# A change to a kernel

A Trainium2 kernel in raw Bass. Each change is traced through the code before it is run; then its result is given, and at the end why.

## The inputs

From the reference program:

~~~python
D_MODEL = 1024
BATCH = 1
SEQ = 1024
DEPTH = 1
GRID_W = 64
CTX_LEN = 256
D_MIX = D_MODEL
HG_WIDTH = D_MIX // 2
HG_HEAD_DIM = 128
HG_HEADS = HG_WIDTH // HG_HEAD_DIM
HG_EXPAND = 128
HG_KDIM = HG_HEADS * HG_EXPAND
POOL_WIDTH = D_MIX - HG_WIDTH
POOL_WINDOWS = (2, 4, 8, 16)
POOL_GROUP = POOL_WIDTH // len(POOL_WINDOWS)
IN_COLS = 2 * HG_KDIM + HG_KDIM + 2 * HG_WIDTH + POOL_WIDTH
CHUNK = 64
N_EXPERTS = 32
TOP_K = 4
D_FF = D_MODEL
SWIGLU_LIMIT = 7.0
SWIGLU_ALPHA = 1.702
MOE_BLOCK = 128
EPS = 1e-6
kernel_name = "hybrid_hgrn2_pool_moe_dit_block"
_drawn_inputs = setup_inputs
def setup_inputs(seed: int = 0) -> dict:
    key = jax.random.key(seed)
    ks = jax.random.split(key, 26)
    L, D, E, F = DEPTH, D_MODEL, N_EXPERTS, D_FF
    nrm = lambda k, s, sc: jax.random.normal(k, s, jnp.float32) * sc
    return {
        "x": nrm(ks[0], (BATCH, SEQ, D), 1.0),
        "c": nrm(ks[1], (BATCH, D), 1.0),
        "ctx": nrm(ks[2], (BATCH, CTX_LEN, D), 1.0),
        "c_ctx": nrm(ks[3], (D,), 1.0),
        "w_ada": nrm(ks[4], (L, D, 6 * D), 0.5 / math.sqrt(D)),
        "b_ada": nrm(ks[5], (L, 6 * D), 0.02),
        "g_pre_mix": 1.0 + nrm(ks[6], (L, D), 0.02),
        "g_post_mix": 1.0 + nrm(ks[7], (L, D), 0.02),
        "g_pre_ffn": 1.0 + nrm(ks[8], (L, D), 0.02),
        "g_post_ffn": 1.0 + nrm(ks[9], (L, D), 0.02),
        "w_in": nrm(ks[10], (L, D, IN_COLS), 1.0 / math.sqrt(D)),
        "w_out": nrm(ks[11], (L, D_MIX, D), 1.0 / math.sqrt(D_MIX)),
        "hgrn_lb_logits": nrm(ks[12], (L + 1, 2, HG_KDIM), 0.1),
        "hgrn_norm": 1.0 + nrm(ks[13], (L, HG_WIDTH), 0.02),
        "pool_w": nrm(ks[14], (L, len(POOL_WINDOWS), POOL_GROUP, POOL_GROUP), 1.0 / math.sqrt(POOL_GROUP)),
        "pool_scale": 1.0 + nrm(ks[15], (L, POOL_WIDTH), 0.1),
        "w_router": nrm(ks[16], (L, D, E), 1.0 / math.sqrt(D)),
        "b_router": nrm(ks[17], (L, E), 0.01),
        "w_gate": nrm(ks[18], (L, E, D, F), 1.0 / math.sqrt(D)),
        "b_gate": nrm(ks[19], (L, E, F), 0.01),
        "w_up": nrm(ks[20], (L, E, D, F), 1.0 / math.sqrt(D)),
        "b_up": nrm(ks[21], (L, E, F), 0.01),
        "w_down": nrm(ks[22], (L, E, F, D), 1.0 / math.sqrt(F)),
        "b_down": nrm(ks[23], (L, E, D), 0.01),
    }
def setup_inputs(seed=0):
    import zlib
    import numpy as np
    out = dict(_drawn_inputs(seed))
    spreads = {}
    factors = {'ctx': 6.955,
     'c_ctx': 8.0,
     'g_pre_mix': 3.838,
     'g_post_mix': 3.349,
     'g_post_ffn': 8.0,
     'hgrn_lb_logits': 8.0,
     'hgrn_norm': 5.713,
     'b_router': 3.001,
     'b_gate': 8.0,
     'b_up': 8.0,
     'b_down': 8.0}
    for name, (base, spread) in spreads.items():
        noise = np.random.default_rng([zlib.crc32(name.encode()), seed]).standard_normal(out[name].shape)
        drawn = base * np.exp(spread * noise) if base else spread * noise
        out[name] = __import__('jax').numpy.asarray(drawn.astype(out[name].dtype))
    for name, factor in factors.items():
        out[name] = (out[name] * factor).astype(out[name].dtype)
    return out
~~~

## The kernel

This version passes the check below. Parts that the changes do not touch are left out, as marked.

~~~python
import itertools
from contextlib import ExitStack
import concourse.bass as bass
from concourse import mybir
ALU = mybir.AluOpType
ACT = mybir.ActivationFunctionType
AX_X = mybir.AxisListType.X
F32 = mybir.dt.float32
BF16 = mybir.dt.bfloat16
U32 = mybir.dt.uint32
I32 = mybir.dt.int32
P = 128
# ... lines 13 to 21 left out
BLOCK = 128
GROUP = 32
GROUPS = BLOCK // GROUP
def hybrid_block_kernel(nc, x, c, ctx_tok, c_ctx, w_ada, b_ada, g_pre_mix, g_post_mix, g_pre_ffn,
                        g_post_ffn, w_in, w_out, lb_logits, hgrn_norm, pool_w, pool_scale, w_router,
                        b_router, w_gate, b_gate, w_up, b_up, w_down, b_down, out):
    SEQ, D = x.shape[1], x.shape[2]
    CTX = ctx_tok.shape[1]
    KT = D // P
    TL, TC = SEQ // P, CTX // P
    NT, TOK = TL + TC, SEQ + CTX
    HG = hgrn_norm.shape[1]
    HEADS = HG // P
    NE = w_router.shape[2]
    GRID_H = SEQ // GRID_W
    NG = len(WINDOWS)
    HALF, QUARTER = D // 2, D // 4
    ITEMS = NE + TOP_K * SEQ // BLOCK - 1
    NTAB = ITEMS + 5
    NCOL = NE * SEQ // GROUP
    QW = 256
    NQ = D // QW
    with ExitStack() as st:
        def sem(name):
            return st.enter_context(nc.semaphore(name))
        def region(lo, hi):
            at = [16512 + int(lo * KIB)]
            def take(name, *shape, dt=F32, parts=P):
                n = 2 if dt == BF16 else 4
                for s in shape:
                    n *= s
                t = nc.alloc_sbuf_tensor_at(name, [parts, *shape], dt, offset=at[0])
                at[0] += (n + 31) // 32 * 32
                assert at[0] <= 16512 + hi * KIB, name
# ... lines 56 to 67 stand in the diff
        box = [region(48, 56)("box0", 2048), region(132, 140)("box1", 2048)]
        r = region(141, 165)
        ring = [r(f"w_ring{s}", KT, QW) for s in range(3)]
        r = region(108, 140)
        ring += [r(f"w_first{s}", KT, QW) for s in range(4)]
        r = region(165, 189)
        ring += [r(f"w_first{s}", KT, QW) for s in range(4, 7)]
        diag_t = region(141, 149)("diag_t", 2 * KT, P)
        r = region(64, 108)
        x_all, junk = r("x_all", NT, D), r("junk", D)
        r = region(72, 108)
        Q2 = r("q_dirs", 2, SEQ)
# ... lines 80 to 82 left out
        q_s, o_tok = r("q_sig", SEQ), r("o_tok", TL, P)
        r = region(108, 132)
# ... lines 85 to 87 left out
        q_raw = r("q_raw", SEQ)
        r = region(165, 191)
        states = [r("s_fwd", TL + 1, P), r("s_bwd", TL + 1, P)]
        k_mix = r("k_mix", SEQ)
        kT_sb = [k_mix[:, 0:512], k_mix[:, 512:1024]]
        att, v_tok, sig_g = r("att", TL, P), r("v_tok", NT, P), r("sig_g", TL, P)
        pw_sb = region(191, 193)("pw_sb", NG, P)
        wo_sb = region(0, 32)("w_out", KT, D)
        x1 = region(108, 140)("x1", TL, D)
        r = region(141, 165)
        hx2T = [r("hx2T0", KT, P), r("hx2T1", KT, P)]
        xn_t = [r("xn0", D), r("xn1", D)]
        gain = [None, r("gain_ffn", D)]
        gain[0] = r("gain_mix", D)
        bias_rows = region(185, 187)("bias_rows", 2, QUARTER)
        biasT = region(191, 193)("bias_t", 2 * KT, NE)
        wide_t = region(177, 181)("wide_t", D)
        b_dn = region(173, 177)("b_dn", D, parts=NE)
        wT = region(161, 165)("wT", TL, P, parts=NE)
        r = region(149, 157)
        y0_sb = [r(f"y0_{b}", HALF) for b in range(4)]
# ... lines 109 to 114 stand in the diff
        int_last, int_n = r("int_last", NE, dt=I32), r("int_n", 8, dt=I32)
        tab_v, tab_c, tab_q = r("tab_v", NTAB), r("tab_c", NTAB), r("tab_q", NTAB)
        cnt, end_e, is_it = r("cnt", NE), r("end_e", NE), r("is_it", NE)
        by_e = r("by_e", 3, NE)
        of_it, tab_it, first_it = r("of_it", 3), r("tab_it", 3), r("first_it", 2)
        tab_diag = r("tab_diag", 3, NTAB)
        r = region(165, 173)
# ... lines 122 to 125 left out
        r = region(187, 189)
        top_v, top_f = r("top_v", TL, 8), r("top_f", TL, TOP_K)
        top_i, w_sum = r("top_i", TL, 8, dt=U32), r("w_sum", TL)
        w_route = r("w_route", TL, TOP_K)
        w_j = r("w_j", TOP_K, NE)
        r = region(189, 191)
        many, of_e = r("many", NE, TL), r("of_e", 3, NE)
        slot_at, slot_row = r("slot_at", TL, TOP_K, dt=U32), r("slot_row", TL, TOP_K, 2, dt=I32)
        mask_f, pos_f = r("mask_f", NE), r("pos_f", TOP_K)
        r = region(0, 64)
        w_gu = r("w_gu_e", 2, KT, D)
        w_dn = region(72, 104)("w_down_e", KT, D)
        y_all = region(0, 32)("y_all", TL, D)
# ... lines 139 to 145 stand in the diff
        r = region(189, 191)
        cnt_l, cnt_t = r("cnt_l", GRID_W), r("cnt_t", GRID_W)
        r = region(193, 206.84375)
        masks = r("masks", LEVELS, P)
        ident, ones, vecT = r("ident", P), r("ones", P), r("vecT", 120)
# ... lines 151 to 154 left out
        ssq, rs_v, rs_s, rs_t, rstd = (r(n, 40) for n in ("ssq", "rs_v", "rs_s", "rs_t", "rstd"))
        wr_sb, br_sb = r("wr_sb", KT, NE), r("br_sb", NE, parts=1)
        cnt_c, cnt_r = r("cnt_c", NG, GRID_W), r("cnt_r", NG, GRID_H)
        iota_e, upper_bf, ones_bf = r("iota_e", NE), r("upper_bf", P, dt=BF16), r("ones_bf", P, dt=BF16)
        upper_f = r("upper_f", P)
# ... lines 160 to 167 stand in the diff
        V_BADA, V_GPM, V_GQM, V_GPF, V_GQF, V_C, V_CC = 0, 48, 56, 64, 72, 80, 88
        V_NORM, V_SCALE, V_LB = 96, 100, 104
        chunks, units, homes = [], [], []
        def chunk(parts, new_units, home):
            for u in new_units:
# ... lines 173 to 292 left out
        vec_in, x_in, misc_in = sem("vec_in"), [sem(f"x_in{k}") for k in range(3)], sem("misc_in")
        ring_in = [sem(f"ring_in{s}") for s in range(len(ring))]
        consts, passed = sem("consts"), sem("passed")
        pool_chain, dve_chain, act_chain = sem("pool_chain"), sem("dve_chain"), sem("act_chain")
        vec_psum, vec_sb, cond_sig, cond_ready, lb_ready = (
            sem(n) for n in ("vec_psum", "vec_sb", "cond_sig", "cond_ready", "lb_ready"))
        lb_diff = sem("lb_diff")
        ada_psum, mod_ready = sem("ada_psum"), sem("mod_ready")
        sq_done, var_ready, root_ready = sem("sq_done"), sem("var_ready"), sem("root_ready")
        xn_ready = sem("xn_ready")
        xt0_psum, xt0_act, xt0_dve = sem("xt0_psum"), sem("xt0_act"), sem("xt0_dve")
        hx_act, hx_dve = sem("hx_act"), sem("hx_dve")
        proj_psum, proj_evac = sem("proj_psum"), sem("proj_evac")
        qk_ready, mix_keys, lev_psum, lev_put = (sem(n) for n in ("qk_ready", "mix_keys", "lev_psum", "lev_put"))
        diag_psum, diag_put = sem("diag_psum"), sem("diag_put")
        kT_psum, kT_ready, u_psum, state_ready = sem("kT_psum"), sem("kT_ready"), sem("u_psum"), sem("state_ready")
        o_psum, o_ready = sem("o_psum"), sem("o_ready")
        box_used = sem("box_used")
        gated = sem("gated")
        wo_in, x1_in, brow_in = sem("wo_in"), sem("x1_in"), sem("brow_in")
        diag_ready, fm_ready, zeros_set = sem("diag_ready"), sem("fm_ready"), sem("zeros_set")
        yx_psum, yx_used, xn2_ready, xt2_psum, xt2_ready = (
            sem(n) for n in ("yx_psum", "yx_used", "xn2_ready", "xt2_psum", "xt2_ready"))
        xn2_out, y_in = [sem(f"xn2_out{k}") for k in range(2)], [sem(f"y_in{t}") for t in range(TL)]
        logit_psum = sem("logit_psum")
        top_diff, top_exp, mask_ready, cum_ready, pos_psum = (
            sem(n) for n in ("top_diff", "top_exp", "mask_ready", "cum_ready", "pos_psum"))
        diag_tab, tab_psum, tables, logit_read = (sem(n) for n in ("diag_tab", "tab_psum", "tables", "logit_read"))
# ... lines 321 to 327 stand in the diff
        w_full_ready, wT_psum, wT_ready, y0_psum, y0_ready = (
            sem(n) for n in ("w_full_ready", "wT_psum", "wT_ready", "y0_psum", "y0_ready"))
        b_dn_in, y0_out = sem("b_dn_in"), [sem(f"y0_out{b}") for b in range(len(y0_sb))]
        y_added = sem("y_added")
        fin_sq, fin_scaled, fin_dve, fin_pool, out_done = (
            sem(n) for n in ("fin_sq", "fin_scaled", "fin_dve", "fin_pool", "out_done"))
        Y_ZERO = 1
# ... lines 335 to 344 left out
        def item_expert(eng, m):
            if isinstance(m, int) and m == 0:
                return 0
            return eng.value_load(int_e[0:1, bass.ds(m, 1)], min_val=0, max_val=NE - 1)
        def item_size(eng, m):
            return eng.value_load(int_v[0:1, bass.ds(m, 1)], min_val=0, max_val=GROUPS - 1)
        def item_column(eng, m):
            return eng.value_load(int_c[0:1, bass.ds(m, 1)], min_val=0, max_val=NCOL - GROUPS)
        def item_pair(eng, m):
            return eng.value_load(int_q[0:1, bass.ds(m, 1)], min_val=0, max_val=16 * NE + 15)
        def last_item_of(eng, e):
            return eng.value_load(int_last[0:1, bass.ds(e, 1)], min_val=0, max_val=ITEMS - 1)
        def rows_of(w, e, k):
            return w[bass.ds(e, 1), :, k, :].rearrange("o p n -> p (o n)")
        def apart(eng):
            eng.sem_inc(passed, 1)
# ... lines 361 to 366 left out
        def _(sp):
            def ring_load(n):
                at = 0
                for w, col, width in chunks[n][0]:
                    sp.dma_start(ring[homes[n]][:, :, at:at + width],
                                 cols(w)[:, :, col:col + width]).then_inc(ring_in[homes[n]], 16)
                    at += width
            for k, (t0, nt, _) in enumerate(XPARTS):
                src = x[0] if t0 < TL else ctx_tok[0]
                lo = t0 % TL * P
                sp.dma_start(x_all[:, t0:t0 + nt, :], src[lo:lo + nt * P, :].rearrange("(t p) d -> p t d", p=P)
# ... lines 378 to 382 left out
            for n in range(KT):
                sp.dma_start(wr_sb[n % 4 * GROUP:(n % 4 + 1) * GROUP, n // 4:KT:2, :],
                             w_router[0, n * P:(n + 1) * P, :].rearrange("(q f) e -> f q e", f=GROUP)
                             ).then_inc(misc_in, 16)
            sp.dma_start(br_sb[:], b_router).then_inc(misc_in, 16)
            sp.wait_ge(consts, 3)
            sp.dma_start(pw_sb[:], pool_w[0].rearrange("g c d -> c g d")).then_inc(misc_in, 16)
            for n in range(KT + 2, len(chunks)):
                chunk_is_used(sp, chunk_before(n))
                ring_load(n)
            sp.wait_ge(proj_psum, last_hx)
            for k in range(KT):
                sp.dma_start(wo_sb[:, k, :], w_out[0, k * P:(k + 1) * P, :]).then_inc(wo_in, 16)
            sp.wait_ge(qk_ready, 16 * (HEADS - 1) + 2)
            sp.wait_ge(diag_psum, 2 * HEADS)
            sp.wait_ge(box_used, NG)
            sp.dma_start(x1[:], x[0].rearrange("(t p) d -> p t d", p=P)).then_inc(x1_in, 16)
            sp.wait_ge(o_psum, 2 * HEADS)
            for m, b in enumerate((b_gate, b_up)):
                rows = b[0].rearrange("e (b j f) -> j e b f", j=4, f=GROUP)
                for j in range(4):
                    sp.dma_start(bias_rows[j * NE:(j + 1) * NE, m, :].rearrange("e (b f) -> e b f", f=GROUP),
                                 rows[j]).then_inc(brow_in, 16)
            sp.wait_ge(gated, 2 * HEADS)
            for k in range(KT):
                sp.dma_start(w_dn[:, k, :], W_DOWN[0, :, k, :]).then_inc(dn_in[k], 16)
            for t in range(TL):
                sp.wait_ge(xn2_ready, t + 1)
                sp.dma_start(xn_dram[t * P:(t + 1) * P, :], xn_t[t % 2][:]).then_inc(xn2_out[t % 2], 16)
            sp.wait_ge(yx_psum, TL)
            sp.dma_start(b_dn[:], b_down[0]).then_inc(b_dn_in, 16)
            for k in range(KT):
                sp.dma_start(w_gu[:, 0, k, :], W_GATE[0, :, k, :]).then_inc(gu_in[k], 16)
                sp.dma_start(w_gu[:, 1, k, :], W_UP[0, :, k, :]).then_inc(gu_in[k], 16)
            sp.wait_ge(slots_put, 16 * TL * TOP_K)
            for j in range(4):
                sp.dma_start(slot_tab[j * GROUP:(j + 1) * GROUP].rearrange("i c v -> i (c v)"), slot_rows
                             ).then_inc(slots_in, 16)
            sp.wait_ge(tables, 1)
            n_last = last_item(sp)
            with sp.Fori(0, NE - 1) as e:
                last = last_item_of(sp, e)
                for k in range(KT):
# ... lines 426 to 432 stand in the diff
                if t in FIN_POOL:
                    sp.wait_ge(fin_pool, FIN_POOL.index(t) + 1)
                else:
                    sp.wait_ge(fin_dve, sum(u not in FIN_POOL for u in range(t + 1)))
                sp.dma_start(out[0, t * P:(t + 1) * P, :], x1[:, t, :]).then_inc(out_done, 16)
            sp.wait_ge(out_done, 16 * TL)
        @block.gpsimd
        def _(pool):
            count = [0]
            def link(ins):
                count[0] += 1
                ins.then_inc(pool_chain, 1)
                pool.wait_ge(pool_chain, count[0])
            G = nc.gpsimd
            G.memset(box[0][:], 0.0).then_inc(zeros_set, 1)
            link(G.memset(ident[:], 0.0))
            G.affine_select(out=ident[:], in_=ident[:], compare_op=ALU.not_equal, fill=1.0, base=0,
                            pattern=[[-1, P]], channel_multiplier=1).then_inc(consts, 1)
            link(G.memset(row_sel[:], 0.0))
            for s in range(2):
                for j in range(4):
                    link(G.affine_select(out=row_sel[:, s:s + 1], in_=row_sel[:, s:s + 1], compare_op=ALU.not_equal,
                                         fill=1.0, base=-(32 * j + s), pattern=[[0, 1]], channel_multiplier=1))
            pool.sem_inc(consts, 1)
            link(G.memset(ones[:], 1.0))
            link(G.memset(masks[:], 1.0))
            for lv in range(LEVELS):
# ... lines 460 to 462 left out
                for d in range(2):
                    lo = h * d
                    link(G.affine_select(out=m[:, :, 1 - d, :], in_=m[:, :, 1 - d, :], compare_op=ALU.is_ge, fill=0.0,
                                         base=-lo, pattern=[[-2 * h, nb], [0, h]], channel_multiplier=1))
                    link(G.affine_select(out=m[:, :, 1 - d, :], in_=m[:, :, 1 - d, :], compare_op=ALU.is_ge, fill=0.0,
                                         base=lo + h - 1, pattern=[[2 * h, nb], [0, h]], channel_multiplier=-1))
            link(G.memset(upper_f[:], 1.0))
            link(G.affine_select(out=upper_f[:], in_=upper_f[:], compare_op=ALU.is_gt, fill=0.0, base=0,
                                 pattern=[[1, P]], channel_multiplier=-1))
            G.tensor_copy(upper_bf[:], upper_f[:])
            link(G.tensor_copy(ones_bf[:], ones[:]))
            for n, tabl in ((GRID_W, cnt_c), (GRID_H, cnt_r)):
                link(G.iota(cnt_t[:, 0:n], pattern=[[1, n]], base=0, channel_multiplier=0,
                            allow_small_or_imprecise_dtypes=True))
                for g, w in enumerate(WINDOWS):
                    link(G.tensor_scalar(tabl[:, g, :], cnt_t[:, 0:n], float(w // 2), float(n), ALU.add, ALU.min))
                    link(G.tensor_scalar(cnt_l[:, 0:n], cnt_t[:, 0:n], float(-(w // 2)), 0.0, ALU.add, ALU.max))
                    link(G.tensor_tensor(tabl[:, g, :], tabl[:, g, :], cnt_l[:, 0:n], ALU.subtract))
            G.iota(iota_e[:], pattern=[[1, NE]], base=0, channel_multiplier=0, allow_small_or_imprecise_dtypes=True)
            G.iota(slot_const[:, :, 0], pattern=[[0, TL]], base=0, channel_multiplier=1,
                   allow_small_or_imprecise_dtypes=True)
            G.iota(slot_const[:, :, 1], pattern=[[P, TL]], base=0, channel_multiplier=0,
# ... lines 485 to 504 stand in the diff
                pool.wait_ge(slots_found, t + 1)
                for j in range(TOP_K):
                    G.indirect_dma_start(slot_dram, bass.IndirectOffsetOnAxis(ap=slot_at[:, t, j:j + 1], axis=0),
                                         slot_row[:, t, j, :], None).then_inc(slots_put, 16)
            def spread_weights(t):
                link(G.tensor_tensor(w_j[:], oh_j[:, t], slot_row[:, t, :, 1:2].bitcast(F32).to_broadcast([P, TOP_K, NE]),
                                     ALU.mult))
                link(G.tensor_tensor(w_j[:, 0:2, :], w_j[:, 0:2, :], w_j[:, 2:4, :], ALU.add))
                G.tensor_tensor(w_full[:, t, :], w_j[:, 0, :], w_j[:, 1, :], ALU.add).then_inc(w_full_ready, 1)
                pool.wait_ge(w_full_ready, t + 1)
            for t in range(TL):
                put_slots(t)
                spread_weights(t)
            for k in range(2):
                pool.wait_ge(xn2_out[k], 16 * TL // 2)
# ... lines 520 to 565 stand in the diff
                G.tensor_tensor(x1[:, t, :], x1[:, t, :], y_all[:, t, :], ALU.add).then_inc(fin_pool, 1)
        @block.scalar
        def _(act):
            A = nc.scalar
            count = [0]
            def link(ins):
                count[0] += 1
                ins.then_inc(act_chain, 1)
                act.wait_ge(act_chain, count[0])
            def root(n, lo, hi):
                act.wait_ge(var_ready, n + 1)
                A.activation(rs_s[:, lo:hi], rs_v[:, lo:hi], ACT.Sqrt).then_inc(root_ready, 1)
# ... lines 578 to 585 left out
            A.activation(sigc[:], vecT[:, V_C:V_C + 2 * KT], ACT.Sigmoid).then_inc(cond_sig, 1)
            act.wait_ge(lb_diff, 1)
            A.activation(lbT[:, 0, :], lbd[:], ACT.Sigmoid)
            A.activation(lbT[:, 1, :], lbd[:], ACT.Sigmoid, scale=-1.0).then_inc(lb_ready, 1)
            def evacuate(us):
                for ui in us:
# ... lines 592 to 594 left out
                    if kind == "a":
# ... lines 596 to 598 left out
                        A.copy(ada_rows[:, ai % 2, :], b[:, 0:QW]).then_inc(proj_evac, 1)
                    elif kind == "v":
# ... lines 601 to 603 left out
                        if t < TL:
                            A.copy(v_tok[:, t, :], b[:, 0:P])
                            A.activation(sig_g[:, t, :], b[:, P:2 * P], ACT.Sigmoid).then_inc(proj_evac, 1)
                        else:
                            A.copy(v_tok[:, t, :], b[:, 0:P]).then_inc(proj_evac, 1)
                    elif kind == "f":
# ... lines 610 to 612 left out
                        lo, hi = ((0, 512), (512, SEQ), (SEQ, TOK))[part]
                        A.activation(sig_f[d][:, lo:hi], b[:, 0:hi - lo], ACT.Sigmoid)
                        A.activation(sig_k[d][:, lo:hi], b[:, 0:hi - lo], ACT.Sigmoid, scale=-1.0
                                     ).then_inc(proj_evac, 1)
                    elif kind == "q":
# ... lines 618 to 620 left out
                        A.activation(q_s[:, part * 512:part * 512 + 512], b, ACT.Sigmoid)
                        A.copy(q_raw[:, part * 512:part * 512 + 512], b).then_inc(proj_evac, 1)
                    elif kind == "u":
                        g, part = a[:2]
                        A.copy(mixT[:, HEADS + g, part * 512:part * 512 + 512], b).then_inc(proj_evac, 1)
                    elif kind == "p":
                        g, half = a[:2]
                        A.activation(mixT[:, HEADS + g, half * 512:half * 512 + 512], b, ACT.Copy,
                                     scale=vecT[:, V_SCALE + g:V_SCALE + g + 1]).then_inc(proj_evac, 1)
                    elif kind == "t":
# ... lines 631 to 633 left out
                        A.activation(mixT[:, h, half * 512:half * 512 + 512], b, ACT.Copy,
                                     scale=vecT[:, V_NORM + h:V_NORM + h + 1]).then_inc(proj_evac, 1)
                    elif kind == "gain":
                        k, half = a[:2]
                        A.copy(gain[k][:, half * HALF:(half + 1) * HALF], b).then_inc(proj_evac, 1)
            def squares(k):
                t0, nt, _ = XPARTS[k]
                act.wait_ge(x_in[k], 16)
                for t in range(t0, t0 + nt):
                    ins = A.activation(junk[:], x_all[:, t, :], ACT.Square, accum_out=ssq[:, t:t + 1])
# ... lines 644 to 647 left out
            def turned(part):
                for g in X_ACT:
# ... lines 650 to 653 left out
                    A.copy(hxT[:, k, t0 * P:(t0 + nt) * P], ps[:, 3 + g % 4, 0:nt * P]).then_inc(xt0_act, 1)
# ... lines 655 to 665 left out
            for g in range(0, len(XGROUPS), 2):
                k, t0, nt, s = XGROUPS[g]
                cs = slice(t0 * P, (t0 + nt) * P)
                A.activation(hxT[:, k, cs], hxT[:, k, cs], ACT.Identity, bias=mod[:, k, s:s + 1],
                             scale=A1[:, k, s:s + 1]).then_inc(hx_act, 1)
            act.wait_ge(xt0_psum, len(XGROUPS))
            evacuate(range(n_ada_first, window[0]))
            def mix_of_keys(h, lv):
# ... lines 674 to 677 left out
                for d in range(2):
                    last = A.copy(k_mix[:].rearrange("p (b two j) -> p b two j", two=2, j=w)[:, :, d, :],
                                  Kd[d][:, 0:SEQ].rearrange("p (b two j) -> p b two j", two=2, j=w)[:, :, d, :])
                last.then_inc(mix_keys, 1)
            for h in range(HEADS):
# ... lines 683 to 690 left out
                for j, (d, lo, hi) in enumerate(BATCHES):
# ... lines 692 to 694 left out
                    A.copy(kT_sb[j % 2][:, 0:(hi - lo) * P], ps[:, 5, 0:(hi - lo) * P]).then_inc(kT_ready, 1)
                    evacuate(head_units[h][LEVELS + j])
                for half in range(2):
                    act.wait_ge(o_psum, 2 * h + half + 1)
                    for k in range(4):
                        ch = 4 * half + k
                        link(A.activation(o_junk[:], ps[:, 5 + half, k * P:(k + 1) * P], ACT.Square,
                                          accum_out=ssq[:, h * TL + ch:h * TL + ch + 1]))
                    A.copy(o_tok[:, 4 * half:4 * half + 4, :],
# ... lines 704 to 706 left out
            def transposed_tile(t):
# ... lines 708 to 712 left out
                for k in range(KT):
                    last = A.activation(hx2T[t % 2][:, k, :], ps[:, 5 + k // 4, (k % 4) * P:(k % 4 + 1) * P],
                                        ACT.Identity, bias=fm_q[:, 1, k:k + 1], scale=fm_q[:, 0, k:k + 1])
                last.then_inc(xt2_ready, 1)
            def exponents(t):
                act.wait_ge(top_diff, t + 1)
                A.activation(w_route[:, t, :], w_route[:, t, :], ACT.Exp, accum_out=w_sum[:, t:t + 1]
                             ).then_inc(top_exp, 1)
            for t in range(TL):
                b = YX_BANK[t % 2]
                act.wait_ge(yx_psum, t + 1)
                A.activation(wide_t[:], ps[:, b:b + 2, :].rearrange("p a n -> p (a n)"), ACT.Square,
# ... lines 725 to 732 left out
                A.activation(xn_t[t % 2][:], x1[:, t, :], ACT.Square, accum_out=ssq[:, 0:1]).then_inc(sq_done, 1)
                root(ROOT_YX + 1 + 2 * t, 0, 1)
                if t >= 3:
                    exponents(t - 3)
                    A.activation(rs_s[:, 39:40], ones[:, 0:1], ACT.Sqrt)
# ... lines 738 to 740 left out
            def weights_turned(t0, nt):
                act.wait_ge(wT_psum, t0 + nt)
                A.copy(wT[:, t0:t0 + nt, :], ps[0:NE, 6 + t0 // 4, 0:nt * P].rearrange("p (t s) -> p t s", s=P)
                       ).then_inc(wT_ready, nt)
            def first_rows(t):
                for h in range(2):
# ... lines 747 to 751 left out
                    A.copy(y0_sb[b][:], ps[:, Y0_BANK[n % 4], :]).then_inc(y0_ready, 1)
                    act.wait_ge(y0_ready, n + 1)
                    act.dma_start(y_dram[t * P:(t + 1) * P, h * HALF:(h + 1) * HALF], y0_sb[b][:]
# ... lines 755 to 763 left out
            def rows_scaled(m):
                act.wait_ge(xr_ready, m + 1)
                if not (isinstance(m, int) and m < 1):
                    act.wait_ge(gu_used, m * KT)
                    apart(act)
                for k in range(KT):
                    last = A.activation(xT[:, k, :].rearrange("p (g i) -> p g i", i=GROUP), xr[:, :, k, :],
                                        ACT.Identity, bias=fm[:, 1, k:k + 1], scale=fm[:, 0, k:k + 1])
                last.then_inc(xT_ready, 1)
            def sigmoid(m):
                act.wait_ge(gate_ready, m + 1)
                A.activation(sig_t[:].rearrange("p g b i -> p g (b i)"),
                             guT[:, :, 0].rearrange("p g b i -> p g (b i)"), ACT.Sigmoid, scale=SWIGLU_ALPHA
                             ).then_inc(sig_ready, 1)
# ... lines 778 to 789 stand in the diff
            n_last = last_item(act)
            rows_scaled(0)
            rows_scaled(1)
            sigmoid(0)
            rows_begun(act, range(2, 4))
            with act.Fori(0, n_last) as i:
# ... lines 796 to 802 left out
            weighted_rows(n_last)
            A.activation(rs_s[:, 0:1], rs_v[:, 0:1], ACT.Sqrt)
            for g, (lo, hi) in enumerate(FIN):
                for t in range(lo, hi):
                    act.wait_ge(y_in[t], 16)
                    A.activation(wide_t[:], y_all[:, t, :], ACT.Square, accum_out=ssq[:, t:t + 1]).then_inc(fin_sq, 1)
# ... lines 809 to 811 left out
        def _(dve):
            V = nc.vector
            count = [0]
            def link(ins):
                count[0] += 1
                ins.then_inc(dve_chain, 1)
                dve.wait_ge(dve_chain, count[0])
            n_root = [0]
            def rsqrt(n, lo, hi, width):
                n = n_root[0]
                n_root[0] += 1
                c_ = slice(lo, hi)
# ... lines 824 to 840 left out
            def normed(k):
                t0, nt, _ = XPARTS[k]
                dve.wait_ge(sq_done, k + 1)
                rsqrt(k, t0, t0 + nt, D)
# ... lines 845 to 870 left out
            for g in range(1, len(XGROUPS), 2):
                k, t0, nt, s = XGROUPS[g]
                cs = slice(t0 * P, (t0 + nt) * P)
# ... lines 874 to 890 left out
            def blocks(v, h, half, lo=0, n=SEQ):
# ... lines 892 to 895 left out
            def box_means(g):
                w = WINDOWS[g]
                dve.wait_ge(y_added, 16 * Y_ZERO)
                dve.wait_ge(slots_begun, 32)
# ... lines 900 to 902 left out
                src, dst = box
# ... lines 904 to 940 left out
            for h in range(HEADS):
# ... lines 942 to 945 left out
                for d in range(2):
                    col = d * HEADS + h
                    V.tensor_scalar(Fd[d], sig_f[d][:], lbT[:, 1, col:col + 1], lbT[:, 0, col:col + 1],
                                    ALU.mult, ALU.add)
                    link(V.tensor_scalar(Kd[d], sig_k[d][:], lbT[:, 1, col:col + 1], None, ALU.mult))
                V.tensor_tensor(q_raw[:], Kd[0][:, 0:SEQ], Kd[1][:, 0:SEQ], ALU.add)
                for d in range(2):
                    V.tensor_tensor(Qd[d], q_s[:], Fd[d][:, 0:SEQ], ALU.mult).then_inc(qk_ready, 1)
                if h:
                    gate_head(h - 1)
                for half in range(2):
                    dve.wait_ge(diag_psum, 2 * h + half + 1)
                    V.copy_predicated(att[:, 4 * half:4 * half + 4, :],
                                      ident[:].bitcast(U32).unsqueeze(1).to_broadcast([P, 4, P]),
                                      ps[:, 5 + half, :].rearrange("p (c t) -> p c t", t=P)).then_inc(diag_put, 1)
                dve.wait_ge(diag_put, 2 * h + 2)
                for lv in range(LEVELS):
# ... lines 963 to 966 left out
                    for d in range(2):
                        q_half, k_half = (1, 0) if d == 0 else (0, 1)
                        V.tensor_tensor(blocks(Qd[d], w, q_half), blocks(Qd[d], w, q_half),
                                        firsts(Fd[d], w, 1 - q_half, SEQ), ALU.mult)
# ... lines 971 to 975 left out
                    for part in range(2):
                        V.copy_predicated(att[:, 4 * part:4 * part + 4, :],
                                          masks[:, lv, :].bitcast(U32).unsqueeze(1).to_broadcast([P, 4, P]),
# ... lines 979 to 1013 left out
            for b in range(4):
                for q in range(4):
                    last = V.tensor_copy(fm_q[b * GROUP:(b + 1) * GROUP, :, 2 * q:2 * q + 2],
                                         fm[q * GROUP:(q + 1) * GROUP, :, b:KT:4])
# ... lines 1018 to 1020 left out
            def choose(t):
# ... lines 1022 to 1029 left out
                link(V.tensor_reduce(out=mask_f[:], in_=oh_j[:, t].rearrange("p j e -> p e j"), axis=AX_X, op=ALU.add))
# ... lines 1031 to 1039 left out
                    V.tensor_copy(cum_bf[:, t, :], mask_bf[:, t, :]).then_inc(cum_ready, 1)
            def place(t):
                dve.wait_ge(pos_psum, t + 1 if t < TL - 1 else TL + 1)
                V.tensor_tensor(of_j[:], oh_j[:, t], ps[:, 0, t * NE:(t + 1) * NE].unsqueeze(1).to_broadcast(
                    [P, TOP_K, NE]), ALU.mult).then_inc(slot_read, 1)
# ... lines 1045 to 1051 stand in the diff
                                            op0=ALU.logical_shift_right, op1=ALU.bitwise_or))
                V.scalar_tensor_tensor(out=slot_at[:, t, :], in0=top_i[:, t, 0:TOP_K], scalar=5,
                                       in1=half_at[:, t, :], op0=ALU.logical_shift_left, op1=ALU.bitwise_or)
                V.scalar_tensor_tensor(out=slot_row[:, t, :, 0], in0=lo_j[:, t, :], scalar=-4.0,
                                       in1=tok_c[:, t:t + 1].to_broadcast([P, TOP_K]), op0=ALU.mult, op1=ALU.add)
# ... lines 1057 to 1062 left out
            for t in range(TL):
                b = YX_BANK[t % 2]
                dve.wait_ge(sq_done, len(XPARTS) + 1 + 2 * t)
                rsqrt(ROOT_YX + 2 * t, 0, 1, D)
# ... lines 1067 to 1071 left out
                rsqrt(ROOT_YX + 1 + 2 * t, 0, 1, D)
# ... lines 1073 to 1075 left out
                V.tensor_scalar(xn_t[t % 2][:].rearrange("p (q b f) -> p q b f", q=4, f=GROUP),
                                x1[:, t, :].rearrange("p (b q f) -> p q b f", q=4, f=GROUP), rstd[:, 0:1], None,
# ... lines 1078 to 1090 left out
            link(V.tensor_reduce(out=by_e[:, 1, :], in_=many[:], axis=AX_X, op=ALU.add))
# ... lines 1092 to 1094 left out
            link(V.scalar_tensor_tensor(out=is_it[:], in0=by_e[:, 1, :], scalar=float(-BLOCK), in1=cnt[:],
                                        op0=ALU.mult, op1=ALU.add))
            link(V.tensor_scalar(by_e[:, 2, :], is_it[:], float(-GROUP), None, ALU.is_le))
            for q in (2, 3):
                link(V.scalar_tensor_tensor(out=by_e[:, 2, :], in0=is_it[:], scalar=float(-q * GROUP),
# ... lines 1100 to 1102 left out
            link(V.tensor_reduce(out=tab_it[:, 0:1], in_=is_it[:], axis=AX_X, op=ALU.add))
# ... lines 1104 to 1107 left out
            link(V.tensor_reduce(out=of_it[:], in_=of_e[:], axis=AX_X, op=ALU.add))
# ... lines 1109 to 1113 left out
            link(V.tensor_scalar(tab_it[:, 1:2], of_it[:, 0:1], float(GROUPS), None, ALU.mult))
# ... lines 1115 to 1127 left out
            V.scalar_tensor_tensor(out=tab_q[:], in0=t_e, scalar=float(GROUPS), in1=tab_v[:], op0=ALU.mult, op1=ALU.add)
            link(V.scalar_tensor_tensor(out=tab_c[:], in0=t_e, scalar=float(SEQ // GROUP), in1=tab_c[:], op0=ALU.mult,
                                        op1=ALU.add))
            V.tensor_scalar(int_c[:], tab_c[:], float(NCOL - GROUPS), None, ALU.min)
# ... lines 1132 to 1134 left out
            def swiglu(m, lk):
# ... lines 1136 to 1145 left out
                lk(V.tensor_tensor(both, both, biasT[:, :, bass.ds(e, 1)].unsqueeze(1).to_broadcast(
                    [P, GROUPS, 2 * KT, GROUP]), ALU.add))
# ... lines 1148 to 1152 left out
                if not (isinstance(m, int) and m < 1):
                    dve.wait_ge(d_used, m * KT)
                    apart(dve)
                V.tensor_tensor(hT[:].rearrange("p g b i -> p g (b i)"), u,
                                sig_t[:].rearrange("p g b i -> p g (b i)"), ALU.mult).then_inc(hT_ready, 1)
            def rows_turned(m):
                dve.wait_ge(xg_in, m * (16 * GROUPS) + 16 * GROUPS)
                if not (isinstance(m, int) and m < 1):
                    dve.wait_ge(xT_ready, m)
                V.transpose(xr[:].rearrange("p g b i -> p (g b i)"), xg[:].rearrange("p g c -> p (g c)")
# ... lines 1163 to 1168 stand in the diff
            n_last = last_item(dve)
            base = count[0]
            LOOP_LINKS = 3
            with dve.Fori(0, n_last) as i:
                at = [0]
                def lk(ins):
                    at[0] += 1
                    ins.then_inc(dve_chain, 1)
                    dve.wait_ge(dve_chain, i * LOOP_LINKS + (base + at[0]))
# ... lines 1178 to 1180 left out
            done = n_last * LOOP_LINKS
            n_tail = [0]
            def lk(ins):
                n_tail[0] += 1
                ins.then_inc(dve_chain, 1)
                dve.wait_ge(dve_chain, done + (base + n_tail[0]))
            for g, (lo, hi) in enumerate(FIN):
                dve.wait_ge(fin_sq, hi)
                c_ = slice(lo, hi)
                V.tensor_scalar(rs_v[:, c_], ssq[:, c_], 1.0 / D, EPS, ALU.mult, ALU.add).then_inc(var_ready, 1)
# ... lines 1191 to 1204 left out
        def _(pe):
# ... lines 1206 to 1221 left out
            def run(us):
                for ui in us:
# ... lines 1224 to 1257 left out
                    else:
                        for k in range(KT):
# ... lines 1260 to 1264 left out
                            elif kind == "f":
                                h, d, part = a[:3]
                                lo, hi = ((0, 512), (512, SEQ), (SEQ, TOK))[part]
# ... lines 1268 to 1296 left out
            def queries_of_level(at, w):
                return bass.AP(Q2, at, [[2 * SEQ, P], [2 * w, P // (2 * w)], [SEQ + w, 2], [1, w]])
            for h in range(HEADS):
# ... lines 1300 to 1303 left out
                for half in range(2):
                    for k in range(4):
                        cs = slice((4 * half + k) * P, (4 * half + k + 1) * P)
# ... lines 1307 to 1441 left out
            def gate_up(m, loaded, size):
# ... lines 1443 to 1445 left out
                apart(pe)
# ... lines 1447 to 1455 left out
            def gate_up_of(loaded, groups, ends):
                for k in range(KT):
                    pe.wait_ge(gu_in[k], loaded)
                    for g in groups:
                        for j in range(4):
                            last = T.matmul(
                                ps[j * GROUP:(j + 1) * GROUP, g, :].rearrange("p (w b f) -> p w b f", w=2, f=GROUP),
                                xT[:, k, g * GROUP:(g + 1) * GROUP],
                                w_gu[:, :, k, :].rearrange("p w (b q f) -> p w b q f", q=4, f=GROUP)[:, :, :, j, :],
# ... lines 1465 to 1467 left out
            def down(m, size):
# ... lines 1469 to 1471 left out
                apart(pe)
# ... lines 1473 to 1481 left out
            def down_of(m, groups, ends):
                for k in range(KT):
                    pe.wait_ge(dn_in[k], m * 16 + 16)
                    for g in groups:
                        for j in range(4):
                            last = T.matmul(
                                ps[j * GROUP:(j + 1) * GROUP, 4 + g // 2, g % 2 * QUARTER:(g % 2 + 1) * QUARTER],
# ... lines 1489 to 1493 left out
            n_last, n_before = last_item(pe), item_before_last(pe)
# ... lines 1495 to 1525 left out
~~~

## The check

Each version is built for the chip and then run in the instruction-level simulator with its race detector on. The run must end, and the outputs must be finite and agree with the reference within bounds. A version can fail by a data race, a semaphore race, a deadlock, NaN or inf, wrong values, a read of memory that it has not written, or a refusal by the build. The simulator fills memory that was never written with NaN and refuses most reads of bytes that still belong to an earlier tile.

## Change 1, to the kernel above

~~~diff
--- before.py
+++ after.py
@@ -56,12 +56,11 @@
                 return t
             return take
         ps = st.enter_context(nc.psum_tensor("ps", [P, 8, 512], F32))
-        xn_dram = nc.dram_tensor("xn_rows", [SEQ + GROUP, D], F32).ap()
-        y_dram = nc.dram_tensor("y_rows", [SEQ + GROUP, D], F32).ap()
+        xn_dram = nc.dram_tensor("xn_rows", [SEQ + BLOCK, D], F32).ap()
+        y_dram = nc.dram_tensor("y_rows", [SEQ + BLOCK, D], F32).ap()
         slot_dram = nc.dram_tensor("slot_rows", [GROUP * NCOL, 2], I32).ap()
         slot_rows = slot_dram.rearrange("(i c) v -> i (c v)", i=GROUP)
         xn_quarters = xn_dram.rearrange("r (q c) -> (r q) c", q=4)
-        y_quarters = y_dram.rearrange("r (q c) -> (r q) c", q=4)
         hxT = region(0, 40)("hxT", KT, TOK)
         vec_rows = region(0, 1)("vec_rows", P, parts=120)
         mixT = region(40, 72)("mixT", 2 * HEADS, SEQ)
@@ -109,6 +108,7 @@
         r = region(181, 185)
         y0_sb += [r(f"y0_{b}", HALF) for b in range(4, 6)]
         slot_tab = region(64, 72)("slot_tab", NCOL, 2, dt=I32)
+        row_tab = region(169.5, 170.5)("row_tab", NCOL // GROUPS, dt=I32)
         r = region(104, 108)
         int_e, int_v = r("int_e", NTAB, dt=I32), r("int_v", NTAB, dt=I32)
         int_c, int_q = r("int_c", NTAB, dt=I32), r("int_q", NTAB, dt=I32)
@@ -139,7 +139,7 @@
         r = region(141, 149)
         xg, xr = r("xg", GROUPS, QUARTER), r("xr", GROUPS, KT, GROUP)
         r = region(149, 157)
-        hT, yrow = r("hT", GROUPS, KT, GROUP), r("yrow", GROUPS, QUARTER)
+        hT, yrow = r("hT", GROUPS, KT, GROUP), r("yrow", D)
         sig_t = region(161, 165)("sig_t", GROUPS, KT, GROUP)
         xT = region(177, 181)("xT", KT, BLOCK)
         guT = region(181, 189)("gu_t", GROUPS, 2, KT, GROUP)
@@ -160,8 +160,9 @@
         slot_const, tok_c = r("slot_const", TL, 2), r("tok_c", TL)
         pos_j, lo_j = r("pos_j", TL, TOP_K, dt=U32), r("lo_j", TL, TOP_K, dt=U32)
         lo_at, half_at = r("lo_at", TL, TOP_K, dt=U32), r("half_at", TL, TOP_K, dt=U32)
-        idx_g, idx_s = r("idx_g", GROUPS, dt=I32), r("idx_s", GROUPS, dt=I32)
+        idx_g, idx_s = r("idx_g", GROUPS, dt=I32), r("idx_s", 1, dt=I32)
         base_row, row_q, base_f = r("base_row", GROUPS, dt=I32), r("row_q", GROUPS), r("base_f", GROUPS)
+        spare = region(207.5, 207.875)("spare", 1)
         r = region(206.84375, 207.875)
         o_junk = r("o_junk", P)
         fm, fm_q = r("fm", 2, KT), r("fm_q", 2, KT)
@@ -321,7 +322,7 @@
         gu_in, dn_in = [[sem(f"{m}_in{k}") for k in range(KT)] for m in ("gu", "dn")]
         slot_read, slots_found, slots_begun, slots_put, slots_in = (
             sem(n) for n in ("slot_read", "slots_found", "slots_begun", "slots_put", "slots_in"))
-        gidx_made, sidx_made = sem("gidx_made"), sem("sidx_made")
+        row_tab_made, gidx_made, sidx_made = sem("row_tab_made"), sem("gidx_made"), sem("sidx_made")
         xg_in, xr_ready, xT_ready = sem("xg_in"), sem("xr_ready"), sem("xT_ready")
         gu_used, gate_ready, gu_evac, sig_ready = (sem(n) for n in ("gu_used", "gate_ready", "gu_evac", "sig_ready"))
         hT_ready, d_used, yr_ready = sem("hT_ready"), sem("d_used"), sem("yr_ready")
@@ -426,7 +427,7 @@
                     sp.wait_ge(gu_used, last * KT + (k + 1))
                     sp.dma_start(w_gu[:, 0, k, :], rows_of(W_GATE, e + 1, k)).then_inc(gu_in[k], 16)
                     sp.dma_start(w_gu[:, 1, k, :], rows_of(W_UP, e + 1, k)).then_inc(gu_in[k], 16)
-            sp.wait_ge(y_added, n_last * (16 * GROUPS) + 16 * (Y_ZERO + GROUPS))
+            sp.wait_ge(y_added, n_last * 16 + 16 * (Y_ZERO + 1))
             for t in range(TL):
                 sp.dma_start(y_all[:, t, :], y_dram[t * P:(t + 1) * P, :]).then_inc(y_in[t], 16)
             for t in range(TL):
@@ -485,20 +486,22 @@
                    allow_small_or_imprecise_dtypes=True)
             G.iota(tok_c[:], pattern=[[4 * P, TL]], base=-4 * SEQ, channel_multiplier=4,
                    allow_small_or_imprecise_dtypes=True)
-            G.iota(base_f[:], pattern=[[0, GROUPS]], base=4 * SEQ, channel_multiplier=4,
-                   allow_small_or_imprecise_dtypes=True)
             link(G.memset(row_q[:], 3.0))
             for q in (3, 2, 1):
                 link(G.affine_select(out=row_q[:], in_=row_q[:], compare_op=ALU.is_ge, fill=float(q - 1),
                                      base=-GROUP * q, pattern=[[0, GROUPS]], channel_multiplier=1))
+            link(G.iota(spare[:], pattern=[[0, 1]], base=SEQ, channel_multiplier=1,
+                        allow_small_or_imprecise_dtypes=True))
+            link(G.iota(base_f[:], pattern=[[4 * GROUP, GROUPS]], base=4 * SEQ, channel_multiplier=4,
+                        allow_small_or_imprecise_dtypes=True))
             link(G.tensor_scalar(row_q[:], row_q[:], float(1 - 4 * GROUP), None, ALU.mult))
             link(G.tensor_tensor(base_f[:], base_f[:], row_q[:], ALU.add))
             link(G.tensor_copy(base_row[:], base_f[:]))
             pool.sem_inc(consts, 1)
             pool.wait_ge(zeros_set, 1)
             pool.wait_ge(mod_ready, 1)
-            pool.dma_start(y_dram[SEQ:SEQ + GROUP, :], box[0][0:GROUP, 0:D]).then_inc(y_added, 16)
-            pool.dma_start(xn_dram[SEQ:SEQ + GROUP, :], box[0][0:GROUP, 0:D]).then_inc(slots_begun, 16)
+            pool.dma_start(y_dram[SEQ:SEQ + BLOCK, :], box[0][:, 0:D]).then_inc(y_added, 16)
+            pool.dma_start(xn_dram[SEQ:SEQ + BLOCK, :], box[0][:, 0:D]).then_inc(slots_begun, 16)
             pool.dma_start(slot_rows, box[0][0:GROUP, 0:2 * NCOL].bitcast(I32)).then_inc(slots_begun, 16)
             pool.wait_ge(slots_begun, 32)
             def put_slots(t):
@@ -520,46 +523,41 @@
             pool.wait_ge(slots_in, 16 * 4)
             pool.wait_ge(tables, 1)
             n_last = last_item(pool)
-            def slots_of(m, out_, made):
-                col = item_column(pool, m)
-                G.tensor_tensor(out_[:], slot_tab[:, bass.ds(col, GROUPS), 0:1].rearrange("p s o -> p (s o)"),
-                                base_row[:], ALU.add).then_inc(made, 1)
-                pool.wait_ge(made, m + 1)
-                apart(pool)
             def gather_begun(m):
                 if not (isinstance(m, int) and m < 1):
                     pool.wait_ge(xr_ready, m)
                     apart(pool)
-                slots_of(m, idx_g, gidx_made)
+                col = item_column(pool, m)
+                G.tensor_tensor(idx_g[:], slot_tab[:, bass.ds(col, GROUPS), 0:1].rearrange("p s o -> p (s o)"),
+                                base_row[:], ALU.add).then_inc(gidx_made, 1)
+                pool.wait_ge(gidx_made, m + 1)
+                apart(pool)
             def gather(g):
                 G.indirect_dma_start(xg[:, g, :], None, xn_quarters,
                                      bass.IndirectOffsetOnAxis(ap=idx_g[:, g:g + 1].bitcast(U32), axis=0)
                                      ).then_inc(xg_in, 16)
-            def scatter_begun(m):
+            def scatter(m):
+                col = item_column(pool, m)
+                G.tensor_copy(idx_s[:], row_tab[:, bass.ds(col >> 2, 1)]).then_inc(sidx_made, 1)
+                pool.wait_ge(sidx_made, m + 1)
                 pool.wait_ge(yr_ready, m + 1)
                 apart(pool)
-                slots_of(m, idx_s, sidx_made)
-            def scatter(m, g):
-                pool.wait_ge(y_added, m * (16 * GROUPS) + 16 * (Y_ZERO + g))
-                apart(pool)
-                G.indirect_dma_start(y_quarters, bass.IndirectOffsetOnAxis(ap=idx_s[:, g:g + 1].bitcast(U32), axis=0),
-                                     yrow[:, g, :], None, compute_op=ALU.add).then_inc(y_added, 16)
+                G.indirect_dma_start(y_dram, bass.IndirectOffsetOnAxis(ap=idx_s[:].bitcast(U32), axis=0), yrow[:],
+                                     None, compute_op=ALU.add).then_inc(y_added, 16)
             for m in range(4):
                 gather_begun(m)
                 for g in range(GROUPS):
                     gather(g)
+            pool.wait_ge(row_tab_made, 1)
             rows_begun(pool, range(len(y0_sb)))
             n_before = item_before_last(pool)
             with pool.Fori(0, n_before) as i:
                 gather_begun(i + 4)
-                scatter_begun(i)
                 for g in range(GROUPS):
-                    scatter(i, g)
                     gather(g)
-            for m in (n_before, n_last):
-                scatter_begun(m)
-                for g in range(GROUPS):
-                    scatter(m, g)
+                scatter(i)
+            scatter(n_before)
+            scatter(n_last)
             pool.wait_ge(xg_in, n_last * (16 * GROUPS) + 3 * 16 * GROUPS)
             for t in FIN_POOL:
                 pool.wait_ge(fin_scaled, t + 1)
@@ -778,12 +776,15 @@
             def weighted_rows(m):
                 col = item_column(act, m)
                 act.wait_ge(d_used, m * KT + KT)
-                act.wait_ge(y_added, m * (16 * GROUPS) + 16 * Y_ZERO)
+                act.wait_ge(y_added, m * 16 + 16 * Y_ZERO)
                 apart(act)
                 for g in range(GROUPS):
-                    last = A.activation(yrow[:, g, :], ps[:, 4 + g // 2, g % 2 * QUARTER:(g % 2 + 1) * QUARTER],
-                                        ACT.Copy, scale=slot_tab[:, bass.ds(col + g, 1), 1:2].bitcast(F32).rearrange(
-                                            "p o s -> p (o s)"))
+                    for j in range(4):
+                        js = slice(j * GROUP, (j + 1) * GROUP)
+                        last = A.activation(yrow[g * GROUP:(g + 1) * GROUP, j * QUARTER:(j + 1) * QUARTER],
+                                            ps[js, 4 + g // 2, g % 2 * QUARTER:(g % 2 + 1) * QUARTER], ACT.Copy,
+                                            scale=slot_tab[js, bass.ds(col + g, 1), 1:2].bitcast(F32).rearrange(
+                                                "p o s -> p (o s)"))
                 last.then_inc(yr_ready, 1)
             act.wait_ge(tables, 1)
             act.wait_ge(slots_in, 16 * 4)
@@ -1045,7 +1046,7 @@
                 dve.wait_ge(slot_read, t + 1)
                 link(V.tensor_reduce(out=pos_f[:], in_=of_j[:], axis=AX_X, op=ALU.add))
                 link(V.tensor_copy(pos_j[:, t, :], pos_f[:]))
-                V.tensor_scalar(lo_j[:, t, :], pos_j[:, t, :], GROUP - 1, None, ALU.bitwise_and)
+                V.tensor_scalar(lo_j[:, t, :], pos_j[:, t, :], BLOCK - 1, None, ALU.bitwise_and)
                 link(V.tensor_scalar(lo_at[:, t, :], pos_j[:, t, :], GROUP - 1, 10, ALU.bitwise_and,
                                      ALU.logical_shift_left))
                 link(V.scalar_tensor_tensor(out=half_at[:, t, :], in0=pos_j[:, t, :], scalar=5, in1=lo_at[:, t, :],
@@ -1163,6 +1164,12 @@
                             ).then_inc(xr_ready, 1)
             rows_turned(0)
             rows_turned(1)
+            dve.wait_ge(slots_in, 16 * 4)
+            for g in range(GROUPS):
+                gs = slice(g * GROUP, (g + 1) * GROUP)
+                last = V.tensor_scalar(row_tab[gs, :], slot_tab[gs, g:NCOL:GROUPS, 0], 0.25, spare[gs, 0:1], ALU.mult,
+                                       ALU.add)
+            last.then_inc(row_tab_made, 1)
             rows_begun(dve, range(len(y0_sb)))
             swiglu(0, link)
             rows_turned(2)
~~~

### Trace

1. The diff in order.
 - `xn_dram`, `y_dram`: `SEQ + BLOCK` rows; `y_quarters` removed.
 - `row_tab`: new, 256 int32, at 169.5 to 170.5 KiB.
 - `yrow`: shape `(GROUPS, QUARTER)` becomes `D`.
 - `idx_s`: four columns become one. `spare`: new at 207.5 KiB.
 - `row_tab_made`: new semaphore.
 - SP tail: the `y_added` target changes.
 - Pool constants: `spare` iota added, `base_f` given a step per group. Spare-row zero DMAs grow to 128 rows.
 - Pool: `slots_of` is inlined for the gather; one `scatter(m)` per item replaces four; loop and tail reordered.
 - ACT `weighted_rows`: 16 activations, quadrant to quadrant, new `y_added` target.
 - DVE: `lo_j` masked with `BLOCK - 1`; `row_tab` is built after `rows_turned(1)`.

2. Spare rows. The sources become `box[0][:, 0:D]`, all zeroed by the memset behind `zeros_set`. `y_added` still gets 16 and `slots_begun` still 32, so `box_means` sees the same counts. Closed.

3. Gather index values. `tok_c` is 4·tok − 4096, and `slot_row` is that minus 4·`lo_j`, with `lo_j` = pos & 127 = 32g + i. `base_f` at p = 32q + i, group g, is 4096 + 4p + 128g, and `row_q` adds −127q, giving 4096 + 4i + q + 128g. A used slot sums to 4·tok + q. An empty slot gives 4(1024 + 32g + i) + q, whose row is at most 1151, inside 1152. This needs item columns that are multiples of 4. Experts start at multiples of 32, `tab_it` is scaled by `GROUPS`, and the clamp is 1020; the middle of the computation is left out. `lo_at` keeps `GROUP - 1`, so slot addresses are unchanged.

4. Row table values. On partitions 32g..32g+31, `row_tab` takes column g + 4c of `slot_tab`, times 0.25, plus `spare` = 1024 + p. That gives tok − 1024 − (32g + i) + 1024 + 32g + i = tok; empty gives 1024 + p. All products are exact in fp32, and the 128 indices of an item are distinct, as an expert sees a token once. The pointer scalar sits on the input's partitions. Closed.

5. Space. `r` from 206.84375 holds `o_junk` 512 B, `fm` 64 B, `fm_q` 64 B, ending at 207.46875; `spare` takes 32 B from 207.5. The region bound ends at 16512 + 212864 = 229376 bytes, exactly 224 KiB. `idx_s` still rounds to 32 bytes, so its neighbours stay. `yrow` keeps 4096 bytes. `row_tab` lies inside the 165 to 173 region, whose tiles are on lines left out. `slots_in` lies behind every `place`, so position scratch is dead by then; if `w_full` were there, the PE transposes would matter. The printed lines do not decide it.

6. Is `row_tab` written before it is read, and is `spare`? `spare` has a link on Pool before the slot DMAs, and DVE waits `slots_in` 64, which follows `slots_put`. Pool waits `row_tab_made` 1 before the first `scatter`. Does that wait make a cycle? Pool first does `gather_begun(3)`, needing `xr_ready` 3 from `rows_turned(2)`; DVE writes `row_tab` before `swiglu(0)` and needs only gathers 0 and 1 for that. No cycle.

7. `weighted_rows`. `down_of` leaves quarter j of group g's rows on PSUM partitions 32j. The new code writes `yrow[32g.., 256j..]` from there, with the weight from `slot_tab[js, col + g, 1]` on the same input partitions. The result is row 32g + i with its quarters in order, as `row_tab` expects. All starts are quadrant starts, and the passing DVE copy into `fm_q` also changes quadrants, though for ACT the Trainium skill does not say. ScalarE's queue is FIFO and the increment is on the last.

8. `y_added` counts. ACT waits 16m + 16: item 0 needs 16 (zeros only), item 1 needs 32 (scatter 0 landed), item `n_last` needs all earlier ones. SP waits 16·`n_last` + 32, which is zeros plus `n_last` + 1 scatters. Scatter m waits `yr_ready` m + 1, itself behind ACT's wait for scatter m − 1, so two accumulations are never in flight together and `yrow` is not overwritten early. Closed.

9. Who orders `idx_s`? Old order: `pool.wait_ge(yr_ready, m + 1)`, then `slots_of(m, idx_s, sidx_made)`. That wait stood behind all of item m − 1's scatters through ACT's `y_added` wait. New order: `G.tensor_copy(idx_s[:], row_tab[...]).then_inc(sidx_made, 1)`, then `pool.wait_ge(sidx_made, m + 1)`, and only then `pool.wait_ge(yr_ready, m + 1)`. Can the copy of item m meet scatter m − 1 still reading its indices?

10. First trip: `scatter(0)` has no earlier scatter. Middle trip i: between scatter i − 1 and the copy stands `gather_begun(i + 4)`, waiting `xr_ready` i + 4, hence `rows_turned(i + 3)` and ACT's `rows_scaled(i + 2)`. Whether that follows `weighted_rows(i)` is on left-out lines, so the loop is open.

11. Tail: `scatter(n_before)` then `scatter(n_last)`. Pool issues the indirect DMA reading `idx_s`, loads a register, and copies into the same `idx_s`. No `y_added` wait, no `yr_ready` wait and no gather lies between. Does Pool's queue order it? The Trainium skill's GPSIMD page says consecutive Pool instructions are no barrier between the Q7 cores, and its DMA page says a pair of those cores generates the descriptors. The indices span 128 partitions, so the copy may overwrite some of them while the DMA still reads them. The known order for a DMA's operands is its completion semaphore, and none is awaited before the copy. `idx_g`, by contrast, is rewritten only after `xr_ready`, behind `xg_in`.

12. Remaining: `col >> 2` reaches at most 255 of 256 columns; whether the builder takes the shift is not shown. `gather` after the final trip still ends at the `xg_in` count used before.

13. Weighing. Values, counts and waits all close. The unordered rewrite of the single `idx_s` in the tail occurs on every schedule, if the detector holds a DMA's index read open until completion. If it counts that read as finished at issue, the version would probably pass. Second in line is the unseen neighbour of `row_tab`. The forecast is a data race on `idx_s`.

Verdict before the run: it fails with a data race (chance of passing: 40 in 100).

### Result

The version failed with a data race.

~~~text
RaceCondition: Single-core race (core 0)
WRITE(idx_s_187) without proper synchronization with prior op READ(idx_s_187) that updates y_added to 32, but this WRITE only waited on y_added >= 16.
Prior Instruction I-1066 :  PL DMACopy out=[dt.float32@y_rows_set:[[1024, 1152], [1, 1024]]] in=[dt.float32@yrow_148_set:[[1024, 128], [1, 1024]], dt.uint32@idx_s_187_set:[[1, 128], [1, 1]], R[Pool_last_index_1064]] queue=qPoolDynamic mode=Copy oob_is_err=True cce_op=AluOpType.add single_packet=False ant_dge_precooked=False  update:S[y_added]+=16
Current Instruction I-1052 :  PL TensorCopy out=[dt.int32@idx_s_187_set:[[1, 128], [1, 1]]] in=[dt.int32@row_tab_106_set:R[Pool_tmp_1057][[256, 128], [1, 1]]]  update:S[sidx_made]++1
~~~

## Trying a fix

Steps 9 and 10 asked this; step 11's tail has it too. `y_added` 32 is zeros plus scatter 0; the copy's lower number, I-1052 against I-1066, points to item 1 in the loop. The write knew 16. It needs `yr_ready` `m + 1` first; the printed `idx_g` already waits.

~~~diff
--- before.py
+++ after.py
@@ -538,8 +538,9 @@
                                      ).then_inc(xg_in, 16)
             def scatter(m):
+                pool.wait_ge(yr_ready, m + 1)
+                apart(pool)
                 col = item_column(pool, m)
                 G.tensor_copy(idx_s[:], row_tab[:, bass.ds(col >> 2, 1)]).then_inc(sidx_made, 1)
                 pool.wait_ge(sidx_made, m + 1)
-                pool.wait_ge(yr_ready, m + 1)
                 apart(pool)
                 G.indirect_dma_start(y_dram, bass.IndirectOffsetOnAxis(ap=idx_s[:].bitcast(U32), axis=0), yrow[:],
~~~

For m above 0, `yr_ready` `m + 1` follows ACT's wait for `y_added` 16m + 16, so scatter m − 1 has finished reading `idx_s` before the copy, in loop and tail alike. Counts and space stay; the same waits change order, and ACT never waits for `sidx_made`, so no cycle arises. The risk left is a fault that the stop hid, such as wrong values from the 128-row scatter or a later race. The passing version's index write had the same order, which favours a pass. Chance of passing: 86 in 100.

The patched version passed the check.

The run confirms the repaired order for this check; it was not run on a chip. The patch cures the fault. The copy for item m now follows `weighted_rows(m)`, so the overlap of the two is given up. "Counts and space stay" misses one count: each `scatter` gains an `apart(pool)`, one more `passed` increment per item. That ACT never waits for `sidx_made` is read from the printed lines alone, as ACT's loop body is left out; the run ended without a deadlock. No run tested loop and tail separately.

## Why change 1 failed

The deciding rule, borne out by the message, is that the check holds an indirect DMA's index read open until its semaphore update. Rewriting the single `idx_s` needs that completion carried to Pool first.

Before the change, `scatter_begun` awaited `yr_ready` ahead of the index write, which carried ACT's `y_added` wait.

Harm on a chip is unsettled. The Trainium skill's GPSIMD page denies a barrier between Q7 cores.

The trace in hindsight. The forecast was right. Step 9 decided it, by setting the copy ahead of `yr_ready`.

Step 10 left the loop "open" on left-out ACT lines, and the failing run answers it: no sufficient order came through them. Steps 11 and 13 placed the fault in the tail; the ids point to the loop. The tail has the same gap by the code, but no message names it. The patched version covers both, as its wait sits inside `scatter`.

Step 13's "waits all close" went too far: step 10 had left the loop open, and the order was missing there. Step 13's doubt about when the read ends is settled for the checker. The patched version keeps `row_tab`'s place, `col >> 2` and the quadrant-crossing activations, so those doubts of steps 5, 7 and 12 close for this check, not for a chip.

To carry over. When a wait is moved below a compute engine's rewrite of a tile that a DMA reads, work out for each rewrite after the first, in the loop and after it, which value of that DMA's completion semaphore the rewriting engine has already been made to see, directly or through another engine.
